# A change to a kernel

A Trainium2 kernel in Tile. Each change is traced through the code before it is run; then its result is given, and at the end why.

## The reference

~~~python
import numpy as np
def setup_inputs():
    batch, n_heads, seq_t, seq_s, channels = 8, 12, 512, 512, 64
    return {
        "x": np.random.randn(batch, n_heads, seq_t, channels).astype(np.float32),
        "y": np.random.randn(batch, n_heads, seq_s, channels).astype(np.float32),
    }
def reference(x: np.ndarray, y: np.ndarray) -> np.ndarray:
    return np.einsum('bhtc,bhsc->bhts', x, y).astype(np.float32)
import numpy as _np_drawn
_drawn = setup_inputs
def setup_inputs():
    _np_drawn.random.seed(105514959)
    return _drawn()
~~~

## The kernel

This version passes the check below.

~~~python
from contextlib import ExitStack
import concourse.bass as bass
import concourse.tile as tile
from concourse import bass_utils, mybir
from concourse._compat import with_exitstack
@with_exitstack
def kernel_body(
    ctx: ExitStack,
    tc: tile.TileContext,
    x: bass.AP,
    y: bass.AP,
    out: bass.AP,
):
    nc = tc.nc
    B, H, T, C = x.shape
    _, _, S, _ = y.shape
    P = 128
    G = 16
    Q = P // G
    R = T // Q
    NG = B * H // G
    NH = 2 * NG
    V = G // 4
    K = 8
    E = R // K
    D = 32
    SLOTS = 5
    TURNS = NH // 2
    SPLIT = V * NH - 2 * V + 1
    GROUP = 4
    MANY = 2
    BANKS = MANY * K + 2
    BEHIND = {SPLIT: range(3), SPLIT + 4: range(3, 5)}
    APART = [(p + 2 * u, many, first, u) for u in range(2)
             for p, many, first in ((32, 4, 0), (33, 4, 8), (52, 11, 16), (53, 11, 38))]
    REST = 60
    EARLY = 33
    UNITS = ((0, 0, 10), (0, 10, 16), (1, 0, 12), (1, 12, 16))
    fp32 = mybir.dt.float32
    bf16 = mybir.dt.bfloat16
    u32 = mybir.dt.uint32
    COPY = mybir.ActivationFunctionType.Copy
    assert C == 2 * D and S == T and R == 2 * D and Q * V == D
    xv = x.rearrange("b h t c -> (b h t c)").rearrange("(g p n) -> g p n", p=P, n=R * C)
    yv = y.rearrange("b h t c -> (b h t c)").rearrange("(g p n) -> g p n", p=P, n=R * C)
    ov = out.rearrange("b h t s -> (b h t s)").rearrange(
        "(o u h q n) -> o h q u n", u=2, h=V, q=Q * E, n=K * S
    )
    wide = out.rearrange("b h t s -> (b h t s)").rearrange(
        "(o u g q n) -> o g q u n", u=2, g=V // 2, q=Q * E, n=2 * K * S
    )
    LONG = range(2 * V, V * NH - 2)
    LATE = (5, 6, 1, 2, 3, 4, 5, 6, 0, 1, 2, 3, 4, None, 5, 6, 0, 1, 2, 3)
    sb = ctx.enter_context(tc.tile_pool(name="sb", bufs=1))
    ps = ctx.enter_context(tc.tile_pool(name="ps", bufs=1, space=bass.MemoryType.PSUM))
    slot_row = sb.tile([P, SLOTS * K * S], fp32, name="slots")
    slots = [slot_row[:, i * K * S:(i + 1) * K * S] for i in range(SLOTS)]
    keep = sb.tile([P, (NG - 1) * R * D + (2 * NG - 1) * R // 2 * D], u32, name="keep")
    xks = [
        keep[:, i * R * D:(i + 1) * R * D].bitcast(bf16).rearrange("p (r c) -> p r c", c=C)
        for i in range(NG - 1)
    ]
    y_places = [
        keep[:, (2 * (NG - 1) + i) * R // 2 * D:(2 * (NG - 1) + i + 1) * R // 2 * D]
        for i in range(2 * NG - 1)
    ]
    ybs = [y_places[:NG - 1], y_places[NG - 1:]]
    late_row = keep[:, (2 * NG - 1) * R // 2 * D:(2 * NG - 1) * R // 2 * D + 2 * K * S].bitcast(fp32)
    slots += [late_row[:, i * K * S:(i + 1) * K * S] for i in range(2)]
    under_late = {SLOTS: [("yb", 0, b, ch) for b in range(1, NG - 1) for ch in range(2)],
                  SLOTS + 1: [("yb", 1, b, ch) for b in range(NG - 2) for ch in range(2)]}
    spare = sb.tile([P, 2, 2 * D], fp32, name="spare")
    xbs = [sb.tile([P, K * E * D], u32, name=f"xb{half}") for half in range(2)]
    xTs = [sb.tile([P, K * D * E], u32, name=f"xT{i}") for i in range(2)]
    yTs = [sb.tile([P, D * R // 2], u32, name=f"yT{i}") for i in range(2)]
    pms = [ps.tile([P, 4, S], fp32, name=f"pm{i}") for i in range(2)]
    engines = {"act": nc.scalar, "dve": nc.vector, "pool": nc.gpsimd, "pe": nc.tensor, "sp": nc.sync}
    sems, ticks, known, snaps, writer, readers = {}, {}, {e: {} for e in engines}, {}, {}, {}
    def need(name, points, known_by=None, held=None):
        best = {}
        for p, v in points:
            if known[name].get(p, 0) < v:
                best[p] = max(best.get(p, 0), v)
        for p, v in list(best.items()):
            if any(snaps[q, w].get(p, 0) >= v for q, w in best.items() if q != p):
                del best[p]
        if known_by is not None:
            assert all(p in dict(known_by) and v <= dict(known_by)[p] for p, v in best.items())
        for p, v in best.items():
            if held is not None:
                held.append((p, v))
            elif known_by is None:
                engines[name].wait_ge(sems[p], v)
            known[name][p] = v
            for q, w in snaps[p, v].items():
                known[name][q] = max(known[name].get(q, 0), w)
    lanes = {"act": ("act", "ev0", "ev1"), "dve": ("dve", "tr")}
    def emit(name, make, reads=(), writes=(), dma=None, lane=None, known_by=None, held=None):
        points = [writer[r] for r in (*reads, *writes) if r in writer]
        points += [v for w in writes for v in readers.get(w, ())]
        if name == "pool" and name in ticks:
            points.append((name, ticks[name]))
        need(name, points, known_by, held)
        p, step = (lane or name, V if lane == "tr" else 1) if dma is None else (f"dma{dma}", 16)
        if p not in sems:
            sems[p] = tc.alloc_semaphore(p)
        if held is not None:
            held.append(make)
        elif make is not None:
            make().then_inc(sems[p], step)
        at = (p, ticks.get(p, 0) + step)
        ticks[p] = at[1]
        snaps[at] = {**known[name], p: at[1]}
        if dma is None:
            for q in lanes.get(name, (name,)):
                snaps[at][q] = ticks.get(q, 0)
        for r in reads:
            readers.setdefault(r, []).append(at)
        for w in writes:
            writer[w], readers[w] = at, []
    made_slots, loaded, held = [], {}, {}
    in_front = [["dve", "act" if 0 < g < 3 else "pool", "dve", "act"] for g in range(NG)]
    def copy(name, dst, src, reads, writes):
        emit(
            name,
            lambda: nc.scalar.activation(dst, src, COPY)
            if name == "act"
            else engines[name].tensor_copy(dst, src),
            reads,
            writes,
        )
    def both(i):
        return [("slot", i, 0), ("slot", i, 1)]
    def place(o):
        if o < V * NH - len(LATE):
            return (2 * NG + o + 1) % SLOTS
        return LATE[o - V * NH]
    def slot():
        o = len(made_slots) - 2 * NG
        made_slots.append(place(o + (o >= SPLIT)))
        return made_slots[-1]
    def load(n):
        i = loaded[n] = slot()
        emit(
            "sp",
            lambda: nc.sync.dma_start(slots[i], (yv if n % 2 else xv)[n // 2]),
            writes=both(i),
            dma=i,
        )
    def compress(n):
        i = loaded.pop(n)
        g = n // 2
        if n % 2 == 0:
            xk = g % (NG - 1)
            dst = xks[xk].rearrange("p r c -> p (r c)")
            copy("act", dst, slots[i], both(i), [("xk", xk)])
            return
        ys = slots[i].rearrange("p (r c) -> p r c", c=C)
        for half in range(2):
            b = g % (NG - 1 + half)
            yv2 = ybs[half][b].bitcast(bf16).rearrange("p (j c w) -> p j w c", j=R // 2, w=2)
            for ch in range(2):
                copy(
                    in_front[g][2 * half + ch],
                    yv2[ch * 64:(ch + 1) * 64],
                    ys[half * 64:(half + 1) * 64, :, ch * D:(ch + 1) * D].rearrange(
                        "p (j w) c -> p j w c", w=2
                    ),
                    both(i),
                    [("yb", half, b, ch)],
                )
    def rows_together(i):
        return K if i == SPLIT // V else 2 * K
    def mix(i, name, part):
        g, half = divmod(i, 2)
        ch, u = divmod(part, 2)
        lo = half * 64 + u * D
        xk = g % (NG - 1)
        rows = rows_together(i)
        xv2 = xbs[half].bitcast(bf16).rearrange("p (k e c u) -> p k e c u", k=rows, c=D, u=2)
        copy(
            name,
            xv2[part * D:(part + 1) * D, :, :, :, u],
            xks[xk][lo:lo + D, :, ch * D:(ch + 1) * D].rearrange("p (e k) c -> p k e c", k=rows),
            [("xk", xk)],
            [("xb", half, part)],
        )
    def transposes(i):
        g, half = divmod(i, 2)
        b = g % (NG - 1 + half)
        rows = rows_together(i)
        emit(
            "dve",
            lambda: nc.vector.transpose(
                xTs[half].rearrange("p (k r e) -> p k e r", k=rows, r=D),
                xbs[half].rearrange("p (k e c) -> p k e c", k=rows, c=D),
            ),
            [("xb", half, part) for part in range(4)],
            [("xT", half)],
        )
        emit(
            "dve",
            lambda: nc.vector.transpose(
                yTs[half].rearrange("p (r j) -> p j r", r=D),
                ybs[half][b].rearrange("p (j c) -> p j c", c=D),
            ),
            [("yb", half, b, ch) for ch in range(2)],
            [("yT", half)],
            lane="tr",
        )
    def products(o, k):
        i, half, pm = o // V, o // V % 2, k // 4
        emit("pe", None, [("xT", half), ("yT", half)], [("pm", pm)],
             known_by=[(f"ev{pm}", o + 1), ("tr", (i + 1) * V)])
    def four(j, pm, split):
        half, h = divmod(j, V)
        yT = yTs[half].bitcast(bf16)
        for b in range(4):
            if split:
                xT = xTs[half].bitcast(bf16).rearrange("p (k h m) -> p k h m", k=K, h=V)
                last = nc.tensor.matmul(
                    pms[pm][:, b, :], xT[:, 4 * pm + b, h, :], yT[:, h * S:(h + 1) * S],
                    start=True, stop=True,
                )
                continue
            xT = xTs[half].bitcast(bf16).rearrange("p (k h m) -> p k h m", k=2 * K, h=V)
            for i in range(2):
                at = h // 2 * 2 + i
                last = nc.tensor.matmul(
                    pms[pm][i * 64:(i + 1) * 64, b, :], xT[:, h % 2 * K + 4 * pm + b, at, :],
                    yT[:, at * S:(at + 1) * S],
                    start=True, stop=True,
                )
        return last
    def all_products():
        with nc.tensor.Fori(2 * V, 2 * V * TURNS + 1, 2 * V) as t:
            counts = [nc.tensor.snap(t - i) for i in range(2 * V - 1, 0, -1)] + [t]
            def tile(j, split=False):
                if j % V == 0:
                    nc.tensor.wait_ge(sems["tr"], counts[j + V - 1])
                for pm in range(2):
                    nc.tensor.wait_ge(sems[f"ev{pm}"], counts[j])
                    four(j, pm, split).then_inc(sems["pe"], 1)
            def behind(o):
                for step in held[o]:
                    if callable(step):
                        step().then_inc(sems["pe"], 1)
                    else:
                        nc.tensor.wait_ge(sems[step[0]], step[1])
            with nc.tensor.If(t == 2 * V * TURNS):
                for j in range(V):
                    if j == SPLIT % V:
                        behind(SPLIT)
                    else:
                        tile(j, True)
            with nc.tensor.If(t < 2 * V * TURNS):
                for j in range(V):
                    tile(j)
            for j in range(V, 2 * V):
                tile(j)
                if j == (SPLIT + V) % (2 * V):
                    with nc.tensor.If(t == 2 * V * TURNS):
                        behind(SPLIT + V)
    kept = keep[:, :BANKS * S].bitcast(fp32)
    runs = kept[:, :MANY * K * S].rearrange("p (j n) -> p j n", j=MANY)
    picked = keep[:, (3 * NG + 1) * R // 2 * D:].bitcast(bf16)[:, :BANKS * 96].rearrange("p (b m) -> p b m", b=BANKS)
    def pick():
        half, h = divmod(SPLIT % (2 * V), V)
        xT = xTs[half].bitcast(bf16).rearrange("p (k h q u) -> p k h q u", k=K, h=V, u=2)[:, :, h]
        under = [("yb", 1, NG - 2, ch) for ch in range(2)]
        for at, (p, many, first, u) in enumerate(APART):
            emit(
                "dve",
                lambda: nc.vector.tensor_copy(
                    picked[:, :MANY * K, p:p + 4 * many - 3:4].rearrange("p (j k) e -> p j k e", j=MANY),
                    xT[:, :, first:first + MANY * many, u].rearrange("p k (j e) -> p j k e", j=MANY),
                ),
                [("xT", half)],
                [("picked", at)] + (under if at == 0 else []),
            )
        for u in range(2):
            emit(
                "dve",
                lambda: nc.vector.tensor_copy(
                    picked[:, MANY * K:, 32 + u::4].rearrange("p b (r c) -> p b r c", c=4),
                    xT[:, :, REST:, u].rearrange("p (c b) r -> p b r c", b=2),
                ),
                [("xT", half)],
                [("picked", len(APART) + u)],
            )
    def pieces(o):
        half, h = divmod(SPLIT % (2 * V), V)
        yT = yTs[half].bitcast(bf16)
        held[o] = []
        for g in BEHIND[o]:
            pm = (g - BEHIND[o][0]) % 2
            banks = range(g * GROUP, min(BANKS, (g + 1) * GROUP))
            def make(banks=banks, pm=pm):
                for b, bank in enumerate(banks):
                    last = nc.tensor.matmul(
                        pms[pm][:96, b, :], picked[:, bank, :], yT[:, h * S:(h + 1) * S],
                        start=True, stop=True,
                    )
                return last
            emit(
                "pe", make, [("picked", at) for at in range(len(APART) + 2)] + [("yT", half)],
                [("pm", pm)], held=held[o],
            )
            copy(
                "act" if pm else "dve", kept[:96, banks[0] * S:(banks[-1] + 1) * S],
                pms[pm].rearrange("p j s -> p (j s)")[:96, :len(banks) * S],
                [("pm", pm)], [("xk", g)],
            )
        need("pe", [v for pm in range(2) for v in readers[("pm", pm)]], held=held[o])
    def step(at):
        to = spare[0:17:4, :, at * D // 2:(at + 1) * D // 2]
        emit(
            "pool",
            lambda: nc.gpsimd.dma_start(to, xv[0, 0:5].rearrange("p (a b c) -> p a b c", a=2, c=D)[:, :, 0, :D // 2]),
            dma="side",
        )
    def send():
        dst = [ov[SPLIT // V, SPLIT % V][:, u] for u in range(2)]
        skips = 1
        for p, many, first, u in APART:
            name = "sp" if many == 4 else "pool"
            if name == "pool" and p > 52:
                step(skips)
                skips += 1
            emit(
                name,
                lambda: engines[name].dma_start(
                    dst[u][first:first + MANY * many].rearrange("(j e) n -> e j n", j=MANY),
                    runs[p:p + 4 * many - 3:4],
                ),
                reads=[("xk", g) for g in range(NG - 1)],
                dma=made_slots[-1] if name == "sp" else "side",
            )
        for u, lo, hi in UNITS:
            emit(
                "sp",
                lambda: nc.sync.dma_start(
                    dst[u][REST:].rearrange("r (c n) -> (r c) n", c=4)[lo:hi],
                    kept[32 + u + 4 * lo:4 * hi + 29 + u:4, MANY * K * S:],
                ),
                reads=[("xk", g) for g in range(NG - 1)],
                dma=made_slots[-1],
            )
    def store(o, s):
        i, h = divmod(o, V)
        to, src = ov[i, h], slots[s]
        if i != SPLIT // V:
            second = h % 2
            to = wide[i, h // 2][:, :, second * K * S:(second + 1) * K * S]
            one = place(o - second)
            if o in LONG and place(o - second + 1) == one + 1 != SLOTS:
                if second or o < EARLY:
                    need("sp", [writer[at] for at in both(s)])
                if second:
                    row, at = (slot_row, one) if one < SLOTS else (late_row, 0)
                    to, src = wide[i, h // 2], row[:, at * K * S:(at + 2) * K * S]
                    emit("sp", lambda: nc.sync.dma_start(to, src), reads=both(s - 1) + both(s), dma=s)
                return
        emit("sp", lambda: nc.sync.dma_start(to, src), reads=both(s), dma=s)
    def result(o, s):
        for k in range(0, K, 4):
            pm = k // 4
            products(o, k)
            emit(
                "act",
                lambda: nc.scalar.activation(
                    slots[s][:, k * S:(k + 4) * S], pms[pm].rearrange("p j s -> p (j s)"), COPY
                ),
                [("pm", pm)],
                [("slot", s, pm)] + under_late.pop(s, []) * (pm == 0),
                lane=f"ev{pm}",
            )
        if o < V * NH - 1:
            store(o, s)
    def prepare(i):
        if i < NH:
            transposes(i)
        if i + 1 < NH:
            for part in range(4):
                mix(i + 1, "dve", part)
    with tc.tile_critical(sync_engine=mybir.EngineType.Pool) as work:
        for at in range(2):
            sems[f"ev{at}"] = tc.alloc_semaphore(f"ev{at}")
            ticks[f"ev{at}"] = 1
            nc.scalar.sem_inc(sems[f"ev{at}"], 1)
        for g in range(SLOTS):
            load(g)
        step(0)
        for half, name in enumerate(("dve", "pool")):
            emit(
                name,
                lambda: engines[name].memset(xbs[half], 0.0),
                writes=[("xb", half, part) for part in range(4)],
            )
        front = []
        for n in range(2 * NG):
            if n == 11:
                result(3, slot())
            compress(n)
            mix(n // 4, "pool", n % 4)
            if n == 4:
                transposes(0)
            if n < 5:
                load(n + SLOTS)
            elif n in (6, 8):
                load(n // 2 + 7)
            elif n < 10:
                front.append(slot())
            if n > 7 and n < 11:
                result(n - 8, front[n - 8])
            if n == 9:
                transposes(1)
        prepare(2)
        for o in range(V, V * NH):
            if o != SPLIT:
                result(o, slot())
            if o in BEHIND:
                pieces(o)
            if o == SPLIT:
                for pm in range(2):
                    emit("act", None, lane=f"ev{pm}")
                    nc.scalar.sem_inc(sems[f"ev{pm}"], 1)
            if o == max(BEHIND):
                send()
            if o % V == V - 1:
                prepare(o // V + 2)
            if o == SPLIT - V - 1:
                pick()
        all_products()
    with tc.tile_critical() as rest:
        need("dve", [(p, ticks[p]) for p in ("dmaside", *(f"dma{i}" for i in range(len(slots))))])
    tc.add_manual_dep(
        rest, work.name,
        mybir.DependencyInfo(mybir.DependencyClass.NoSync, mybir.DependencyReason.DATA),
        reason="the transfers are awaited behind the work",
    )
    last = nc.sync.dma_start(wide[NH - 1, V // 2 - 1][:, :, K * S:], slots[made_slots[-1]])
    tc.add_manual_dep(
        last.ins, rest.name,
        mybir.DependencyInfo(mybir.DependencyClass.NoSync, mybir.DependencyReason.DATA),
        reason="the other transfers are awaited while the last store runs",
    )
_INS = ['x', 'y']
_OUTS = [((8, 12, 512, 512), 'float32')]
def kernel(**inputs):
    import numpy as _np
    import concourse.bacc as _bacc
    import concourse.tile as _tile
    from concourse import mybir as _mybir
    from concourse.bass_utils import run_bass_kernel_spmd as _run
    nc = _bacc.Bacc("TRN2", target_bir_lowering=False, num_devices=1)
    arrays, args = {}, []
    for name in _INS:
        a = _np.ascontiguousarray(inputs[name])
        if a.dtype.kind in "iu":
            a = a.astype(_np.int64)
        arrays[f"in_{name}_dram"] = a
        args.append(nc.dram_tensor(f"in_{name}_dram", a.shape, _mybir.dt.from_np(a.dtype), kind="ExternalInput").ap())
    for i, (shape, dtype) in enumerate(_OUTS):
        dt = _mybir.dt.from_np(_np.dtype(dtype))
        args.append(nc.dram_tensor(f"out_{i}_dram", shape, dt, kind="ExternalOutput").ap())
    with _tile.TileContext(nc) as tc:
        kernel_body(tc, *args)
    r = _run(nc, [arrays], core_ids=[0])
    got = tuple(r.results[0][f"out_{i}_dram"] for i in range(len(_OUTS)))
    return got[0]
~~~

## The check

Each version is built for the chip and then run in the instruction-level simulator with its race detector on. The run must end, and the outputs must be finite and agree with the reference within bounds. A version can fail by a data race, a semaphore race, a deadlock, NaN or inf, wrong values, a read of memory that it has not written, or a refusal by the build. The simulator fills memory that was never written with NaN and refuses most reads of bytes that still belong to an earlier tile. Tile gives a tile its slot at its first write; tiles of one tag take their slots in the order in which the code first writes them, while other ready work may be reordered; a deadlock over slots is found when the kernel is built. The race detector takes semaphore waits and drains, with what follows from them, as order. Queue order serves between TensorE's matmuls and transposes, except in the row-tile case below; on another engine it does not order a compute instruction's write after an earlier compute instruction's read, whatever the distance. It also counts as data races, when nothing orders them, two engines on one PSUM bank and 32-partition quadrant, reads included; two matmuls from different row tiles of one tiling mode into one bank and quadrant; and two Pool instructions in which different Q7 cores both read or both write the same 16 partitions, the cores being counted from each operand's start partition. A wait on an engine's compute instruction covers its earlier compute instructions. Most reads of SBUF or PSUM bytes last written under another tensor's name are refused, padding included.

## Change 1, to the kernel above

~~~diff
--- before.py
+++ after.py
@@ -26,11 +26,11 @@
     D = 32
     SLOTS = 5
     TURNS = NH // 2
-    SPLIT = V * NH - 2 * V + 1
+    SPLIT = V * NH - 3 * V + 1
     GROUP = 4
     MANY = 2
     BANKS = MANY * K + 2
-    BEHIND = {SPLIT: range(3), SPLIT + 4: range(3, 5)}
+    BEHIND = {SPLIT: range(3), SPLIT + 2: range(3, 5)}
     APART = [(p + 2 * u, many, first, u) for u in range(2)
              for p, many, first in ((32, 4, 0), (33, 4, 8), (52, 11, 16), (53, 11, 38))]
     REST = 60
@@ -50,7 +50,7 @@
         "(o u g q n) -> o g q u n", u=2, g=V // 2, q=Q * E, n=2 * K * S
     )
     LONG = range(2 * V, V * NH - 2)
-    LATE = (5, 6, 1, 2, 3, 4, 5, 6, 0, 1, 2, 3, 4, None, 5, 6, 0, 1, 2, 3)
+    LATE = (5, 6, 1, 2, 3, 4, 5, 6, 0, None, 1, 2, 3, 4, 5, 6, 0, 1, 2, 3)
     sb = ctx.enter_context(tc.tile_pool(name="sb", bufs=1))
     ps = ctx.enter_context(tc.tile_pool(name="ps", bufs=1, space=bass.MemoryType.PSUM))
     slot_row = sb.tile([P, SLOTS * K * S], fp32, name="slots")
@@ -247,20 +247,17 @@
                         step().then_inc(sems["pe"], 1)
                     else:
                         nc.tensor.wait_ge(sems[step[0]], step[1])
-            with nc.tensor.If(t == 2 * V * TURNS):
-                for j in range(V):
-                    if j == SPLIT % V:
-                        behind(SPLIT)
-                    else:
+            for j in range(V):
+                tile(j)
+            with nc.tensor.If(t == 2 * V * (TURNS - 1)):
+                for j in range(V, 2 * V):
+                    if j != SPLIT % (2 * V):
                         tile(j, True)
-            with nc.tensor.If(t < 2 * V * TURNS):
-                for j in range(V):
+                    if SPLIT + j - SPLIT % (2 * V) in BEHIND:
+                        behind(SPLIT + j - SPLIT % (2 * V))
+            with nc.tensor.If(t != 2 * V * (TURNS - 1)):
+                for j in range(V, 2 * V):
                     tile(j)
-            for j in range(V, 2 * V):
-                tile(j)
-                if j == (SPLIT + V) % (2 * V):
-                    with nc.tensor.If(t == 2 * V * TURNS):
-                        behind(SPLIT + V)
     kept = keep[:, :BANKS * S].bitcast(fp32)
     runs = kept[:, :MANY * K * S].rearrange("p (j n) -> p j n", j=MANY)
     picked = keep[:, (3 * NG + 1) * R // 2 * D:].bitcast(bf16)[:, :BANKS * 96].rearrange("p (b m) -> p b m", b=BANKS)
@@ -433,7 +430,7 @@
                 pick()
         all_products()
     with tc.tile_critical() as rest:
-        need("dve", [(p, ticks[p]) for p in ("dmaside", *(f"dma{i}" for i in range(len(slots))))])
+        need("dve", [(p, ticks[p]) for p in sems if p.startswith("dma")])
     tc.add_manual_dep(
         rest, work.name,
         mybir.DependencyInfo(mybir.DependencyClass.NoSync, mybir.DependencyReason.DATA),
~~~

### Trace

**Step 1. The hunks.**
- Constants: `SPLIT` goes from 41 to 37 and `BEHIND` becomes `{37: range(3), 39: range(3,5)}`. This touches `rows_together`, `mix`, `transposes`, `pick`, `pieces`, `store`, `send`, and the halves of `xTs`/`yTs`.
- `LATE`: `None` moves from index 13 to index 9, and the slot numbers after it shift.
- `all_products`: the split branch moves to turn `t == 40`, tiles 4..7. A `!=` branch takes the other turns. Semaphores `pe`, `ev0`, `ev1`, `tr` and both PSUM tiles are involved.
- `rest`: the final wait walks every name in `sems` starting with `dma`.

**Step 2. Numbers.** NG=6, NH=12, V=4, K=8, TURNS=6, so `V * NH` = 48. `SPLIT` 37 gives i=9, half 1, h=1, and 37 % 8 = 5. `LATE` still has 20 entries, index o-28, and index 9 is o=37. The slots are 36:0, 38:1, 39:2, 40:3, 41:4, 42:5, 43:6, 44:0, 45:1, 46:2, 47:3. `slot()` adds one from count 37 on, so it never reaches `None`.

**Step 3. Does the TensorE stream match the emitted counts?** The emission order is result(36), pieces(37), result(38), result(39), pieces(39), result(40). At t=40, tiles 0..3 are o=32..35, unsplit. Then come tile(4,True), `behind(37)` at j=5, tile(6,True), tile(7,True) and `behind(39)`. The `pe` increments are 2, 3, 2, 2, 2, in the emitted order. `counts[j]` is o+1, so tile 36 waits `ev0` >= 37, and `ev0` stands at 1+36 after result(35). `tr` is awaited at j=4 with counts[7]=40, which is (9+1)*4. The first turn (t=8) and the last (t=48) take the plain branch. How the builder treats `!=` on a register expression is not printed; no fault rests on it.

**Step 4. Do the asserts in `products` hold?** After pieces(37), the closing `need("pe", ...)` covers the readers of both `pm` tiles (dve for g=2, act for g=1), so products(38) needs nothing new. After pieces(39) the same holds for products(40), and the dve snapshot already carries `tr`=44 from `transposes(10)`. For products(44), `tr` 48 equals `(i + 1) * V`. The two `sem_inc` calls at o=37 follow the ScalarE copy's wait on `pe`, which itself follows the TensorE waits on `ev0` and `ev1` at 38. The increments cannot arrive early for those waits.

**Step 5. Is the i=9 layout consistent?** `mix(9)` is issued by `prepare(8)` at o=27 with rows 8; `transposes(9)` at o=31 uses rows 8; the split tiles view `xT` as k=8, h=4, m=128. The innermost `u` is the same in both layouts, so the zeros from `memset` stay where they are needed. i=11 returns to 16 rows and rewrites all other positions.

**Step 6. Does `pick` overwrite live data?** It runs at o=32. `picked` starts at word 19*1024, which is y place 9, `ybs[1][4]`. That is i=9's own y, read by `transposes(9)` at o=31. The first pick lists `under` as written, so DVE waits on that reader in lane `tr`; later picks follow that wait. Slots 5 and 6 cover places 1..8 only.

**Step 7. Does `kept` overwrite x still needed?** It spans 9216 words over `xk` 0..4. The last reader of `xk` 0 is `mix(11)`, issued at o=35 by `prepare(10)`; pieces(37) comes later and waits through `readers`. `xk` 4 was last read by `mix(9)`.

**Step 8. Can `transposes(11)` destroy half 1 too soon?** Unlike half 0 formerly, half 1 is rewritten after the split. At o=39 the code runs pieces, then `send`, then `prepare(11)`. The pieces record reads of `("yT", half)`, so `writes=[("yT", half)]` makes DVE wait for `pe`. TensorE is not waiting for those transposes at that point, so no cycle forms.

**Step 9. Stores.** For i=9, o=36, 38 and 39 go singly through `ov`. 40/41 pair on slots 3,4, 42/43 on `late_row`, 44/45 on 0,1. 46 is single, and 47 is the last store from slot 3.

**Step 10. Which semaphore do the split sends use?** `send()` runs at `max(BEHIND)` = 39, right after store(39). Its SP transfers say `dma=made_slots[-1]`, and `made_slots[-1]` is place(39)=2. Let `dma2` stand at W once the previous store from slot 2 is done. store(39) then has tick W+16. Four SP transfers from `APART` (many == 4) and four from `UNITS` follow on the same `dma2`, up to W+144.

**Step 11. Does anything wait on `dma2` at a middle value?** Slot 2 is used again at o=46. result(46) writes `("slot", 2, pm)`, whose recorded reader is store(39) at `("dma2", W+16)`. The sends list only `xk` reads, so they do not raise that value. ScalarE therefore issues `wait_ge(dma2, W+16)`.

Could `need` drop it? Only if ScalarE already knows `dma2` >= W+16, or another point's snapshot holds it. Between o=39 and 46, results 40..45 wait for slots 3, 4, 5, 6, 0, 1. A DMA's own tick enters its own snapshot but not `known["sp"]`, so the stores on other lanes carry no such value. No engine waits on `dma2` in between. The wait stays.

**Step 12. What can meet it?** The eight sends wait for the copies into `kept`, not for store(39), and ScalarE's wait follows none of their completions. Nine transfers are thus in flight on one semaphore, and W+16 can be reached with shares from several. The Trainium skill's page "DMA: Bandwidth & Descriptors" says that when two DMAs in flight share a semaphore, the wait for the first can pass on the second's early engine completions, and that completion is not FIFO per issuing engine. SP queue order does not help. Before the change the sends shared `dma1` of o=45, a slot not used again; the only later wait was for the final total.

**Step 13. The final wait.** The names starting with `dma` are `dmaside` and the slots' lanes, each at its full tick. This set equals the old one.

**Step 14. Weighing.** The TensorE order, layouts, `picked` and `kept` close. What remains is ScalarE's wait on `dma2` before result(46), which the split transfers' increments can meet in place of store(39)'s. The overwrite of slot 2 is a consequence of the same fault, but the ambiguous wait exists on every schedule. A semaphore race is forecast.

Verdict before the run: it fails with a semaphore race (chance of passing: 8 in 100).

### Result

The version failed with a semaphore race.

~~~text
SemaphoreRace: Activation (I-601) waits for semaphore $103 dma2 >= 128, which can be met by SP (I-538) (incremented it to 128) and also by SP (I-561) (incremented it to 256): on hardware the wait may pass after either.
~~~

## Trying a fix

Steps 10 to 12 found this: `dma2` at 128 is store(39)'s tick, awaited by ScalarE in result(46), and 256 is 128 plus eight sends of 16. The sends must leave every slot's semaphore; one of their own suffices, since `rest` awaits every `dma` name.

~~~diff
--- before.py
+++ after.py
@@ -332,5 +332,5 @@
                 ),
                 reads=[("xk", g) for g in range(NG - 1)],
-                dma=made_slots[-1] if name == "sp" else "side",
+                dma="split" if name == "sp" else "side",
             )
         for u, lo, hi in UNITS:
@@ -342,5 +342,5 @@
                 ),
                 reads=[("xk", g) for g in range(NG - 1)],
-                dma=made_slots[-1],
+                dma="split",
             )
     def store(o, s):
~~~

`dma2` then carries only the slot's own transfers, and store(46) is issued behind the wait for 128. `dmasplit` takes eight increments of 16 and is awaited once, by DVE, at its total of 128. Nothing writes `("xk", g)` after the sends, so no middle value of it is awaited. One more semaphore is allocated. The remaining risk is a second fault in the moved branch or the layouts that the first message hid; steps 3 to 9 make that small. Chance of passing: 88 in 100.

The patched version passed the check.

The pass confirms that the sends' increments on `dma2` were the fault. The patch cures it: the wait before `result(46)` now counts the slot's own transfers alone. It adds no wait but the final one on `dmasplit`, and keeps the change whole for one more semaphore. "The sends must leave every slot's semaphore" is too strong: no transfer here uses slot 5's `dma5`. The patched version was not run on a chip.

## Why change 1 failed

The check's message names the wait and the two increments that can meet it, and the skill page on DMA shows that transfers in flight can do so. The rule is that a wait for one transfer's count must not be reachable by increments that are ordered neither after the wait nor after the increments it counted. Before the change the borrowed semaphore had only its final total left to be awaited. The chip could be harmed too: ScalarE could overwrite slot 2 while its store still reads (not run).

The trace in hindsight. The true cause was reached: steps 10 to 12 decided it. Step 13 is false: "This set equals the old one". The old list names `dma5`; in the failing version no transfer uses `dma5`, because 28/29, 34/35 and 42/43 all store as pairs on `dma6`. The new set is `dma0` to `dma4`, `dma6` and `dmaside`, and the old line would have looked up a missing tick. That is why the hunk was needed; in the patched version it also takes in `dmasplit`. The result settles step 11's question whether the wait survives. Step 3's doubt about `!=` is settled by the pass: the build takes it.

To carry over. When transfers borrow another stream's DMA semaphore, or are moved while they borrow it, look for every wait for a count below theirs, such as the one before a slot is reused. The borrowed increments can meet it unless they are ordered after that wait or after the increments that it counts.
